# A change to a kernel

A Trainium2 kernel in raw Bass. Each change is traced through the code before it is run; then its result is given, and at the end why.

## The inputs

From the reference program:

~~~python
D_MODEL = 1024
BATCH = 1
SEQ = 512
DEPTH = 1
DEC_BATCH = 8
DEC_SEQ = 4
PAST_LEN = 2048
PAGE_SIZE = 128
SSD_HEADS = 8
SSD_HEAD_DIM = 64
SSD_INNER = SSD_HEADS * SSD_HEAD_DIM
SSD_GROUPS = 2
SSD_STATE = 128
SSD_CONV = 4
SSD_CHUNK = 128
CONV_DIM = SSD_INNER + 2 * SSD_GROUPS * SSD_STATE
ATT_HEADS = 8
ATT_HEAD_DIM = 64
ATT_INNER = ATT_HEADS * ATT_HEAD_DIM
IDX_HEADS = 8
IDX_DIM = 64
TOPK_MAX = 256
Q_BLOCK = 128
N_BUCKETS = 32
MAX_DISTANCE = 128
MEM_TOKENS = 256
MEM_HEADS = 4
MEM_HEAD_DIM = 128
MEM_INNER = MEM_HEADS * MEM_HEAD_DIM
PEER_HEADS = 8
PEER_KEYS = 128
PEER_EXPERTS = PEER_KEYS * PEER_KEYS
PEER_HALF = 128
PEER_QDIM = 2 * PEER_HALF
PEER_TOPK = 16
PEER_BLOCK = 128
MIX_WIDTH = SSD_INNER + ATT_INNER
IN_SPLITS = (SSD_INNER, CONV_DIM, SSD_HEADS, ATT_INNER, ATT_INNER, ATT_INNER, IDX_HEADS * IDX_DIM, IDX_DIM, IDX_HEADS)
IN_COLS = sum(IN_SPLITS)
ALPHA = (2.0 * DEPTH) ** 0.25
BETA = (8.0 * DEPTH) ** -0.25
LN_EPS = 1e-5
~~~

The reference program's inputs, by name, type and shape:

~~~text
x_prompt: float32 [1, 512, 1024]
mem_prompt: float32 [1, 256, 1024]
x_sample: float32 [8, 4, 1024]
cache_k: float32 [161, 128, 8, 64]
cache_v: float32 [161, 128, 8, 64]
cache_kidx: float32 [161, 128, 64]
cache_mem_k: float32 [8, 256, 4, 128]
cache_mem_v: float32 [8, 256, 4, 128]
state_ssm: float32 [8, 8, 64, 128]
state_conv: float32 [8, 3, 1024]
page_table: int32 [8, 16]
w_in: float32 [1024, 3664]
conv_w: float32 [4, 1024]
conv_b: float32 [1024]
dt_bias: float32 [8]
a_log: float32 [8]
d_skip: float32 [8]
ssd_norm_w: float32 [512]
rel_bias: float32 [32, 8]
w_out: float32 [1024, 1024]
ln1_g: float32 [1024]
ln1_b: float32 [1024]
w_cq: float32 [1024, 512]
w_ck: float32 [1024, 512]
w_cv: float32 [1024, 512]
w_co: float32 [512, 1024]
ln2_g: float32 [1024]
ln2_b: float32 [1024]
peer_wq: float32 [1024, 2048]
peer_subkeys: float32 [8, 2, 128, 128]
peer_u: float32 [16384, 1024]
peer_v: float32 [16384, 1024]
ln3_g: float32 [1024]
ln3_b: float32 [1024]
~~~

## The kernel

This version passes the check below. Parts that the changes do not touch are left out, as marked.

~~~python
from contextlib import ExitStack
import numpy as np
import concourse.bass as bass
from concourse import mybir
F32 = mybir.dt.float32
F32R = mybir.dt.float32r
I32 = mybir.dt.int32
U32 = mybir.dt.uint32
ALU = mybir.AluOpType
ACT = mybir.ActivationFunctionType
AX_X = mybir.AxisListType.X
P = 128
D = 1024
KD = D // P
SEQ, NB, TS = 512, 8, 4
NS = NB * TS
NT = SEQ + NS
HALF = NT // 2
NTILE = SEQ // P + 1
STILE = NTILE - 1
H, HD = 8, 64
# ... lines 22 to 24 left out
NKEY = PAST + NS
NBUCKET = 32
KV_RING = 2 + NB // 2
MH, MD, MEM = 4, 128, 256
# ... lines 29 to 36 left out
B_XBC, B_Q, B_K, B_QI, B_KI, NBLK = 0, 8, 12, 16, 20, 21
# ... lines 38 to 44 left out
def rows(t):
    return P if t < STILE else NS
def cols(t):
    return slice(t * P, t * P + rows(t))
# ... lines 49 to 54 left out
    def __call__(self, ins, sem=None):
        sem = self.own if sem is None else sem
# ... lines 57 to 60 left out
        self.nc, self.A = nc, A
        self.stack, self.sems = ExitStack(), []
        self.psum = self.stack.enter_context(nc.psum_tensor("psum", [P, 8, 512], F32))
        self.bank = [self.psum[:, i] for i in range(8)]
    def kiS(self, b):
        return self.kvring[HD * (b % 2):HD * (b % 2) + HD, 2 + b // 2]
    def pair(self, i):
        return self.psum[:, 2 * i:2 * i + 2, 0:HALF]
    def keep(self, stack, name, shape, side="left"):
        return stack.enter_context(self.nc.sbuf_tensor(name, shape, F32, side=side))
    def sem(self, name, software_dma=False):
        s = self.nc.alloc_semaphore(name)
        if not software_dma:
            self.sems.append(s)
        return s
# ... lines 76 to 84 left out
            def _(pool):
                for lo, hi in spans:
                    pool.sem_clear(range(lo, hi))
# ... lines 88 to 90 left out
def stage_project(c):
    nc, A, bank = c.nc, c.A, c.bank
    RING = 4
    with ExitStack() as es:
        def sb(name, shape, dt=F32):
            return es.enter_context(nc.sbuf_tensor(name, shape, dt))
# ... lines 97 to 107 left out
        row_mm, row_ev = c.sem("row_mm"), c.sem("row_ev")
        pad_done, store = c.sem("pad_done"), c.sem("proj_store", True)
        kst = [c.sem(f"krow_store{i}", True) for i in range(2)]
        NROW = 3 * NTILE
        with nc.Block() as block:
# ... lines 113 to 126 left out
            def _(pe):
                pe.wait_ge(x_in, 16)
                for j in range(NBLK):
# ... lines 130 to 143 left out
                    if B_K < j <= B_QI:
# ... lines 145 to 147 left out
                        for t in range(NTILE):
                            dst = bank[4 + j % 2][:, t * P:(t + 1) * P] if t < STILE else bank[6 + j % 2][0:NS, 0:P]
# ... lines 150 to 170 left out
            def _(act):
                for j in range(NBLK):
# ... lines 173 to 182 left out
                    if j < B_K:
                        dst = c.qT[:, j - B_Q]
                    elif j < B_QI:
                        dst = c.kT[:, j - B_K]
                    elif j < B_KI:
                        dst = c.qiT[:, j - B_QI]
                    else:
                        dst = c.kiT[:]
# ... lines 191 to 193 left out
                for i in range(3):
                    for t in range(NTILE):
                        act.wait_ge(row_mm, n + 1)
                        dst = (c.z, c.v, c.small)[i]
# ... lines 198 to 217 left out
            def _(pool):
# ... lines 219 to 222 left out
                for j in range(B_K, B_QI):
                    pool.wait_ge(k_ev, j - B_K + 1)
                    o = (j - B_K) * P
                    pool.dma_start(A["k_p"].rearrange("(t p) n -> p t n", p=P)[:, :, o:o + P],
                                   krow[:, j % 2, 0:STILE]).then_inc(kst[j % 2], 16)
                    pool.dma_start(A["k_s"][:, o:o + P], krow[0:NS, j % 2, STILE]).then_inc(kst[j % 2], 16)
                pool.wait_ge(row_ev, NROW)
                pool.dma_start(A["v_p"].rearrange("(t p) n -> p t n", p=P), c.v[:, 0:STILE]).then_inc(store, 16)
                pool.dma_start(A["v_s"], c.v[0:NS, STILE]).then_inc(store, 16)
                pool.dma_start(A["kidx_p"].rearrange("(t p) n -> p t n", p=P),
                               c.small[:, 0:STILE, S_KI:S_KI + HD]).then_inc(store, 16)
                pool.dma_start(A["kidx_s"], c.small[0:NS, STILE, S_KI:S_KI + HD]).then_inc(store, 16)
                pool.wait_ge(store, 16 * (1 + NB + 4))
                pool.wait_ge(kst[0], 64)
                pool.wait_ge(kst[1], 64)
def stage_ssd(c):
    nc, A, bank = c.nc, c.A, c.bank
    with ExitStack() as es:
        def sb(name, shape, dt=F32):
            return es.enter_context(nc.sbuf_tensor(name, shape, dt))
# ... lines 243 to 248 left out
        u, w1, w2 = sb("sp_u", [P, NTILE, H]), sb("sp_1", [P, NTILE, H]), sb("sp_2", [P, NTILE, H])
# ... lines 250 to 254 left out
        hT = sb("stateT", [P, 512])
        rms = sb("rms", [P, 4])
        CTm = sb("CTm", [P, 2, NB, NS])
        stT = sb("stT", [P, NB, 512])
        stN = sb("stN", [P, NB, 4, P])
        aexp64 = sb("aexp64", [NS, H, HD])
# ... lines 261 to 266 stand in the diff
        names = ("dt_pre", "dt_e", "tr_mm", "tr_ev", "a_ready", "cum_mm", "seg_pre", "decay", "ea_pre", "ea_done",
                 "m_ready", "y_mm", "y_done", "sz_done", "rms_pre", "rms_sqrt", "yn_ready", "ynT_mm", "ynT_ev",
                 "xdd_ready", "st_mm", "h_ready", "ho_mm", "ho_ev", "ns_mm", "ns_ev", "eD_mm", "eD_done", "ctm")
        s = {n: c.sem("ssd_" + n) for n in names}
        store = c.sem("ssd_store")
        vec = lambda name, n=P: c.vecs[0:n, VEC[name][0]:VEC[name][0] + VEC[name][1]]
        def by_head(ap, n, width=HD):
            return ap.unsqueeze(2).to_broadcast([n, H, width])
        with nc.Block() as block:
            @block.sync
# ... lines 277 to 291 stand in the diff
                    sample = t == STILE
                    tri = c.tri if not sample else c.triS
                    if t:
# ... lines 295 to 297 left out
                    for k in range(6):
                        dst = bank[0][0:n, k * P:(k + 1) * P] if k < 4 else bank[1][0:n, (k - 4) * P:(k - 3) * P]
                        ins = nc.tensor.transpose(dst, xbcT[:, k, cols(t)], c.ident[:])
                    ins.then_inc(s["tr_mm"], 1)
# ... lines 302 to 316 left out
                    if sample:
                        pe.wait_ge(st_in, 32)
# ... lines 319 to 340 left out
                pe.wait_ge(s["h_ready"], STILE)
# ... lines 342 to 344 left out
                pe.wait_ge(s["xdd_ready"], NTILE)
# ... lines 346 to 357 left out
            @block.scalar
            def _(act):
                link = Link(act, a_own)
# ... lines 361 to 372 stand in the diff
                for t in range(NTILE):
                    n = rows(t)
                    act.wait_ge(s["seg_pre"], t + 1)
                    nc.scalar.activation(seg[0:n, :, 0:n], seg[0:n, :, 0:n], ACT.Exp).then_inc(s["decay"], 1)
                    nc.scalar.activation(ea[0:n, :], acum[0:n, :], ACT.Exp).then_inc(s["ea_done"], 1)
                    nc.scalar.activation(dte[0:n, :], dte[0:n, :], ACT.Exp).then_inc(s["ea_done"], 1)
                    nc.scalar.activation(edl[0:n, :], last_[0:n, :], ACT.Exp).then_inc(s["ea_done"], 1)
# ... lines 380 to 382 left out
                    nc.scalar.activation(c.mixedT[:, 0:4, cols(t)],
                                         bank[1][:, 0:4 * n].rearrange("p (k n) -> p k n", k=4),
                                         ACT.Copy).then_inc(s["ynT_ev"], 1)
                act.wait_ge(s["ho_mm"], 1)
                nc.scalar.activation(ssmo[:], bank[3][:].rearrange("p (k n) -> p k n", k=4),
                                     ACT.Copy).then_inc(s["ho_ev"], 1)
                act.wait_ge(s["eD_mm"], 1)
                nc.scalar.activation(eD[:], bank[2][:, 64:64 + 4 * NB].rearrange("p (k b) -> p k b", k=4),
                                     ACT.Exp).then_inc(s["eD_done"], 1)
            @block.vector
            def _(dve):
# ... lines 394 to 441 left out
                for t in range(NTILE):
                    n = rows(t)
                    sample = t == STILE
# ... lines 445 to 511 left out
def stage_dsa_prompt(c):
    nc, A, bank = c.nc, c.A, c.bank
# ... lines 514 to 516 left out
    with ExitStack() as es:
        def sb(name, shape, dt=F32):
            return es.enter_context(nc.sbuf_tensor(name, shape, dt))
# ... lines 520 to 529 left out
        L = sb("logits", [P, 2, SEQ])
        E = sb("probs", [P, 2, SEQ])
        PT = sb("probsT", [P, 2, NTP, P])
        mx, den, rden = sb("mx", [P, H]), sb("den", [P, H]), sb("rden", [P, H])
        o = sb("att", [P, 512])
        scratch = nc.dram_tensor("bias_scratch", [P, H * 3 * P], F32, kind="Internal").ap()
        pt = c.ptab
# ... lines 537 to 540 left out
        with nc.Block() as block:
# ... lines 542 to 620 left out
            def _(act):
# ... lines 622 to 630 left out
                def attend(t):
                    nk = (t + 1) * P
                    for h in range(H):
# ... lines 634 to 637 left out
                        nc.scalar.activation(E[:, h % 2, 0:nk], L[:, h % 2, 0:nk], ACT.Exp, bias=mx[:, h:h + 1],
                                             accum_out=den[:, h:h + 1]).then_inc(s["exp"], 1)
# ... lines 640 to 718 left out
def stage_dsa_sample(c):
    nc, A, bank = c.nc, c.A, c.bank
    HT = H * TS
    HB = NB // 2
    NKC = PAST // 512
# ... lines 724 to 726 left out
    pt, ring = c.ptab, c.kvring
    with ExitStack() as es:
        def sb(name, shape, dt=F32):
            return es.enter_context(nc.sbuf_tensor(name, shape, dt))
# ... lines 731 to 737 left out
        rS = sb("reluS", [HT, NKEY])
# ... lines 739 to 747 left out
        omask = sb("omask", [HT, 512])
        tsum = sb("tsum", [HT, TS])
        wmask = sb("wmask", [HT, NB, NS])
        Q = sb("Qblk", [P, 2, HB, 4, P])
        Qall = sb("Qall", [P, 2, 4, P])
# ... lines 753 to 759 stand in the diff
        s = {n: c.sem("dsas_" + n, n == "swap_in") for n in names}
        kv_in = [c.sem(f"kv_in{i}") for i in range(RING)]
        kv_used = c.sem("kv_used")
# ... lines 763 to 765 left out
        with nc.Block() as block:
            @block.sync
            def _(sp):
                for dst, src in ((relb, "rel_bias"), (oh, "bucket_past"), (ohn, "bucket_new"),
                                 (exp_rows, "expand_rows"), (hmask, "head_mask"), (omask, "out_mask"),
                                 (tsel, "t_sel"), (tsum, "t_sum"), (wmask, "w_mask")):
                    sp.dma_start(dst[:], A[src]).then_inc(s["c_in"], 16)
# ... lines 773 to 788 left out
            def _(pool):
                for lo in (0, HD):
                    pool.dma_start(swapped[lo:lo + HD], c.qiT[HD - lo:P - lo, :, SEQ:NT]).then_inc(s["swap_in"], 16)
                pool.wait_ge(s["swap_in"], 32)
            @block.scalar
            def _(act):
# ... lines 795 to 803 left out
                for q in range(NKC + 1):
                    w = 512 if q < NKC else NS
                    src = bank[q] if q < NKC else bank[7]
# ... lines 807 to 816 left out
                for g in range(2):
                    act.wait_ge(s["max"], g + 1)
                    for q in range(NKC + 1):
                        part = L[:, g, q * 512:q * 512 + (512 if q < NKC else NS)]
                        nc.scalar.activation(part, part, ACT.Exp, bias=ngm[:, g:g + 1],
                                             accum_out=den[:, g, q:q + 1]).then_inc(s["exp"], 1)
# ... lines 823 to 998 left out
                    link(V.tensor_scalar(L[:, g], L[:, g], rden[:, g:g + 1], None, ALU.mult), s["prob"])
# ... lines 1000 to 1006 left out
def layer_norm(c, link, r, mv, n, gb, out, pre, sqrt_done, count, done):
    V = c.nc.vector
    for q in range(2):
        link(V.bn_stats(mv[0:n, 6 * q:6 * q + 6], r[0:n, q * 512:(q + 1) * 512]))
    link(V.bn_aggr(mv[0:n, 12:14], mv[0:n, 0:12]))
    link(V.tensor_scalar(mv[0:n, 14:15], mv[0:n, 13:14], EPS, None, ALU.add), pre)
    link.eng.wait_ge(sqrt_done, count)
    link(V.reciprocal(mv[0:n, 15:16], mv[0:n, 14:15]))
    link(V.tensor_scalar(r[0:n, :], r[0:n, :], mv[0:n, 12:13], mv[0:n, 15:16], ALU.subtract, ALU.mult))
    link(V.tensor_tensor(r[0:n, :], r[0:n, :], gb[0:n, 0], ALU.mult))
    link(V.tensor_tensor(out[0:n, :], r[0:n, :], gb[0:n, 1], ALU.add), done)
def stage_mix(c):
    nc, A, bank = c.nc, c.A, c.bank
    with ExitStack() as es:
        def sb(name, shape, dt=F32):
            return es.enter_context(nc.sbuf_tensor(name, shape, dt))
# ... lines 1023 to 1025 left out
        mv = sb("mv", [P, 16])
        gb = sb("ln1", [P, 2, D])
        s = {n: c.sem("mix_" + n) for n in ("in", "mm", "res", "pre", "sqrt", "h", "tr_mm", "tr")}
        d_own = c.sem("mix_dve")
        with nc.Block() as block:
            @block.sync
            def _(sp):
                sp.dma_start(w[:], A["w_out"]).then_inc(s["in"], 16)
                sp.dma_start(x[:, 0:STILE], A["x_rows"][0:SEQ].rearrange("(t p) n -> p t n", p=P)).then_inc(s["in"], 16)
                sp.dma_start(x[0:NS, STILE], A["x_rows"][SEQ:NT]).then_inc(s["in"], 16)
                sp.dma_start(gb[:], A["ln1"].to_broadcast([P, 2, D])).then_inc(s["in"], 16)
            @block.tensor
            def _(pe):
# ... lines 1039 to 1048 left out
                for t in range(NTILE):
                    if t >= 2:
                        pe.wait_ge(s["res"], t - 1)
# ... lines 1052 to 1060 left out
            def _(act):
                for t in range(NTILE):
                    n = rows(t)
                    act.wait_ge(s["pre"], t + 1)
                    nc.scalar.activation(mv[0:n, 14:15], mv[0:n, 14:15], ACT.Sqrt).then_inc(s["sqrt"], 1)
                    act.wait_ge(s["tr_mm"], t + 1)
                    nc.scalar.activation(c.hT[:, 0:4, cols(t)], bank[4][:, 0:4 * n].rearrange("p (k n) -> p k n", k=4),
                                         ACT.Copy)
                    nc.scalar.activation(c.hT[:, 4:8, cols(t)], bank[5][:, 0:4 * n].rearrange("p (k n) -> p k n", k=4),
                                         ACT.Copy).then_inc(s["tr"], 1)
            @block.vector
            def _(dve):
# ... lines 1073 to 1075 left out
                for t in range(NTILE):
                    n = rows(t)
                    dve.wait_ge(s["mm"], t + 1)
                    for q in range(2):
                        cs = slice(q * 512, (q + 1) * 512)
                        link(V.scalar_tensor_tensor(r[0:n, t % 2, cs], x[0:n, t, cs], ALPHA,
                                                    bank[2 * (t % 2) + q][0:n, :], ALU.mult, ALU.add),
                             s["res"] if q else None)
                    layer_norm(c, link, r[:, t % 2], mv, n, gb, c.h[:, t], s["pre"], s["sqrt"], t + 1,
# ... lines 1085 to 1119 stand in the diff
                        sp.wait_ge(s["ks_used"], b - 1)
                    sp.dma_start(mkS[:, b % 2], A["cmkT"][b]).then_inc(s[f"ks{b % 2}"], 16)
                for b in range(NB):
# ... lines 1123 to 1186 stand in the diff
                                                       PT[:, h, m, 0:n], start=m == 0, stop=m == 1)
                    else:
                        for b in range(NB):
                            pe.wait_ge(s[f"vs{b % 2}"], 16 * (b // 2 + 1))
                            for h in range(MH):
                                for m in range(2):
                                    ins = nc.tensor.matmul(bank[4][:, h * n + b * TS:h * n + (b + 1) * TS],
                                                           mvS[:, b % 2, m, h * P:(h + 1) * P],
                                                           PT[:, h, m, b * TS:(b + 1) * TS], start=m == 0, stop=m == 1)
# ... lines 1196 to 1278 stand in the diff
    RING = 3
    with ExitStack() as es:
        def sb(name, shape, dt=F32):
            return es.enter_context(nc.sbuf_tensor(name, shape, dt))
        wq = sb("wq", [P, RING, KD, P])
        sk = sb("subkeys", [P, NJ, NKEYS])
        qp = sb("qp", [P, 2, NT])
        S = sb("S", [P, NTILE, NJ * NKEYS])
# ... lines 1287 to 1296 left out
        res = sb("res", [P, 3, P])
        sk_in, q_mm, q_ev = c.sem("sk_in"), c.sem("rq_mm"), c.sem("rq_ev")
# ... lines 1299 to 1303 left out
        with nc.Block() as block:
            @block.sync
            def _(sp):
                sp.dma_start(sk[:], A["subkeysT"]).then_inc(sk_in, 16)
                for j in range(NJ):
                    if j >= RING:
                        sp.wait_ge(q_mm, j - RING + 1)
                    sp.dma_start(wq[:, j % RING], A["wq_blk"][j]).then_inc(wq_in[j % RING], 16)
            @block.tensor
            def _(pe):
                pe.sem_inc(res_mm, 1)
                pe.wait_ge(sk_in, 16)
                def scores(j):
# ... lines 1317 to 1319 left out
                    for t in range(NTILE):
                        dst = bank[4 + j % 2][:, t * P:(t + 1) * P] if t < STILE else bank[6 + j % 2][0:NS, 0:P]
# ... lines 1322 to 1420 left out
GS = 4
NG = NKEYS // GS
TB = 64
# ... lines 1424 to 1426 left out
def stage_gates(c):
    nc, A, bank = c.nc, c.A, c.bank
    with ExitStack() as es:
        def sb(name, shape, dt=F32):
            return es.enter_context(nc.sbuf_tensor(name, shape, dt))
# ... lines 1432 to 1447 left out
            def _(dve):
                def body(tok, n, at, b, u):
                    dve.wait_ge(g_mm, n + 1)
                    for q, (hot, ready) in enumerate(((raw_j, rj_ready), (hot_i, hi_ready))):
                        nc.vector.tensor_tensor(hot[:, u], c.iota[:].unsqueeze(1).to_broadcast([P, 4, P]),
                                                c.slots[:, 1 - q, bass.ds(tok, 4)].unsqueeze(2).to_broadcast([P, 4, P]),
                                                ALU.is_equal).then_inc(ready, 1)
                for _ in rounds(dve, body):
                    pass
            @block.gpsimd
            def _(pool):
                def body(tok, n, at, b, u):
                    pool.wait_ge(rj_ready, n + 1)
                    nc.gpsimd.tensor_tensor(hot_j[:, u], raw_j[:, u],
                                            c.slots[:, 2, bass.ds(tok, 4)].unsqueeze(2).to_broadcast([P, 4, P]),
                                            ALU.mult).then_inc(hj_ready, 1)
                for _ in rounds(pool, body):
                    pass
# ... lines 1466 to 1479 left out
            def _(act):
                act.sem_inc(g_ev, 2)
                def body(tok, n, at, b, u):
                    act.wait_ge(g_mm, n + 3)
                    nc.scalar.activation(G[:, b % 2, :, bass.ds(at, 4)].rearrange("p j t -> p t j"),
                                         bank[u][:].rearrange("p (t j) -> p t j", t=4), ACT.Copy).then_inc(g_ev, 1)
                for b, _ in rounds(act, body):
                    if b + 1 < len(blocks) and b >= 1:
                        act.wait_ge(stored[(b + 1) % 2], 16 * ((b - 1) // 2 + 1))
# ... lines 1489 to 1506 left out
def stage_experts(c):
    nc, A, bank = c.nc, c.A, c.bank
    with ExitStack() as es:
        def sb(name, shape, dt=F32):
            return es.enter_context(nc.sbuf_tensor(name, shape, dt))
# ... lines 1512 to 1532 left out
        with nc.Block() as block:
            @block.sync
            def _(sp):
                def body(g, p, last):
                    for j in range(GS):
                        n = g * GS + j
                        sp.wait_ge(u_split, n + 1)
                        src = A["uT"][bass.ds(n, 1)] if not isinstance(n, int) else A["uT"][n:n + 1]
                        sp.dma_start(u[:, j % 2], src.rearrange("a p k n -> p (a k) n")).then_inc(u_in[j % 2], 16)
                loop(sp, body)
# ... lines 1543 to 1626 left out
            def _(pe):
# ... lines 1628 to 1630 left out
                def body(g, p, last):
                    for j in range(GS):
# ... lines 1633 to 1635 left out
                        for q in range(2):
                            dst, cs = c.pair(j % 2)[:, q], slice(q * HALF, (q + 1) * HALF)
# ... lines 1638 to 1642 left out
                    for k in range(KD):
                        pe.wait_ge(y_added, g * KD + k + 1)
                        for q in range(2):
                            dst, cs = c.pair(2 + k % 2)[:, q], slice(q * HALF, (q + 1) * HALF)
# ... lines 1647 to 1655 left out
def stage_finish(c):
    nc, A, bank = c.nc, c.A, c.bank
    with ExitStack() as es:
        def sb(name, shape, dt=F32):
            return es.enter_context(nc.sbuf_tensor(name, shape, dt))
        r = sb("resid3", [P, D])
        out = sb("yout", [P, NTILE, D])
        st = sb("mv3", [P, 16])
        gb = sb("ln3", [P, 2, D])
        s = {n: c.sem("fin_" + n) for n in ("gb", "mm", "res", "pre", "sqrt", "out", "store")}
        d_own = c.sem("fin_dve")
        with nc.Block() as block:
            @block.tensor
            def _(pe):
                for t in range(NTILE):
                    n = rows(t)
                    if t >= 2:
                        pe.wait_ge(s["res"], t - 1)
                    for k in range(KD):
                        ins = nc.tensor.transpose(bank[2 * (t % 2) + k // 4][0:n, (k % 4) * P:(k % 4 + 1) * P],
                                                  c.hT[:, k, cols(t)], c.ident[:])
                    ins.then_inc(s["mm"], 1)
            @block.scalar
            def _(act):
                for t in range(NTILE):
                    n = rows(t)
                    act.wait_ge(s["pre"], t + 1)
                    nc.scalar.activation(st[0:n, 14:15], st[0:n, 14:15], ACT.Sqrt).then_inc(s["sqrt"], 1)
# ... lines 1684 to 1697 left out
            def _(sp):
                sp.dma_start(gb[:], A["ln3"].to_broadcast([P, 2, D])).then_inc(s["gb"], 16)
                for t in range(NTILE):
                    sp.wait_ge(s["out"], t + 1)
                    dst = A["y_p"][t * P:(t + 1) * P] if t < STILE else A["y_s"]
                    sp.dma_start(dst, out[0:rows(t), t]).then_inc(s["store"], 16)
                sp.wait_ge(s["store"], 16 * NTILE)
def stage_constants(c):
    nc, A = c.nc, c.A
    names = list(c.const)
    const_in = c.sem("const_in")
    with nc.Block() as block:
        @block.sync
        def _(sp):
            for name in names:
                sp.dma_start(c.const[name][:], A["k_" + name]).then_inc(const_in, 16)
            sp.dma_start(c.vecs[:], A["vecs"].to_broadcast([P, NVEC])).then_inc(const_in, 16)
            sp.wait_ge(const_in, 16 * (len(names) + 1))
def build(nc, A, upto=99, dump=None):
    c = Ctx(nc, A)
    with c.stack, ExitStack() as right:
        c.ident = c.keep(c.stack, "ident", [P, P])
        c.iota = c.keep(c.stack, "iota", [P, P])
        c.tri = c.keep(c.stack, "tri", [P, P])
        c.low = c.keep(c.stack, "low", [P, P])
        c.lowneg = c.keep(c.stack, "lowneg", [P, P])
        c.ones = c.keep(c.stack, "ones", [P, P])
        c.triS = c.keep(c.stack, "triS", [NS, NS])
        c.lowS = c.keep(c.stack, "lowS", [NS, NS])
        c.lowSneg = c.keep(c.stack, "lowSneg", [NS, NS])
        c.onesS = c.keep(c.stack, "onesS", [NS, NS])
        c.bsel = c.keep(c.stack, "bsel", [NS, NB])
        c.bcol = c.keep(c.stack, "bcol", [P, NB, NS])
# ... lines 1731 to 1736 stand in the diff
                c.qT = c.keep(att, "qT", [P, 4, NT])
                c.kT = c.keep(att, "kT", [P, 4, NT])
                c.qiT = c.keep(att, "qiT", [P, 4, NT])
                c.kiT = c.keep(att, "kiT", [P, NT])
                c.v = c.keep(att, "v", [P, NTILE, 512])
                c.small = c.keep(att, "small", [P, NTILE, NSMALL])
                with ExitStack() as ssd:
                    c.convin_p = c.keep(ssd, "convin_p", [P, KD, SEQ + 3])
                    c.convin_s = c.keep(ssd, "convin_s", [P, KD, NB, TS + 3])
                    c.z = c.keep(ssd, "z", [P, NTILE, 512])
# ... lines 1747 to 1750 left out
                c.ptab = att.enter_context(nc.sbuf_tensor("ptab", [1, NB * NPAGE], I32))
                c.kvring = c.keep(att, "kvring", [P, KV_RING, 4 * 512])
# ... lines 1753 to 1759 left out
            c.h = c.keep(right, "h", [P, NTILE, D], "right")
            c.hT = c.keep(right, "hT", [P, KD, NT], "right")
            stage_mix(c)
# ... lines 1763 to 1768 stand in the diff
            c.slots = c.keep(routed, "slots", [P, 3, NT], "right")
            stage_route(c)
            if dump and upto <= 7:
# ... lines 1772 to 1775 left out
def shape_constants():
# ... lines 1777 to 1804 left out
    half = NB // 2
# ... lines 1806 to 1870 left out
def kernel(**inputs):
# ... lines 1872 to 1874 left out
    arrays, A = {}, {}
    for name, a in layouts({k: np.asarray(v) for k, v in inputs.items()}).items():
        arrays[f"in_{name}"] = a
        A[name] = nc.dram_tensor(f"in_{name}", a.shape, mybir.dt.from_np(a.dtype), kind="ExternalInput").ap()
    for name, shape in OUTPUTS.items():
        A[name] = nc.dram_tensor(f"out_{name}", shape, F32, kind="ExternalOutput").ap()
    A["gates"] = nc.dram_tensor("gate_table", [NG, P, GCOL], F32, kind="Internal").ap()
# ... lines 1882 to 1884 left out
~~~

## The check

Each version is built for the chip and then run in the instruction-level simulator with its race detector on. The run must end, and the outputs must be finite and agree with the reference within bounds. A version can fail by a data race, a semaphore race, a deadlock, NaN or inf, wrong values, a read of memory that it has not written, or a refusal by the build. The simulator fills memory that was never written with NaN and refuses most reads of bytes that still belong to an earlier tile.

## Change 1, to the kernel above

~~~diff
--- before.py
+++ after.py
@@ -261,6 +261,11 @@
         xddm = sb("xddm", [NS, NB, 512])
         eD = sb("eD", [P, 4, NB])
         ssmo = sb("ssmo", [P, 4, P])
+        memT = stT[:, 0:4].rearrange("p a n -> p (a n)").rearrange("p (k m) -> p k m", k=KD)
+        mvT, mko = stT[:, 4].rearrange("p (a m) -> p a m", a=2), stT[:, 5:7]
+        wkv = stN[:, 0:6].rearrange("p b k n -> p (b k n)").rearrange("p (r k n) -> p r k n", r=3, k=KD)
+        mem_in, wkv_in = c.sem("mem_in"), [c.sem(f"wkv_in{i}") for i in range(3)]
+        mT_mm, mT_ev, mrow_mm, mrow_ev = (c.sem("mem_" + n) for n in ("T_mm", "T_ev", "row_mm", "row_ev"))
         conv_in, st_in = c.sem("ssd_in"), c.sem("state_in")
         conv_done, xbc_ready = c.sem("conv_done"), c.sem("xbc_ready")
         d_own, a_own = c.sem("ssd_dve"), c.sem("ssd_act")
@@ -277,15 +282,47 @@
             def _(sp):
                 sp.dma_start(convw[:], A["conv_w"]).then_inc(conv_in, 16)
                 sp.dma_start(convb[:], A["conv_b"]).then_inc(conv_in, 16)
+                sp.dma_start(memT[:], A["memT"]).then_inc(mem_in, 16)
+                for j in range(2 * MH):
+                    if j >= 3:
+                        sp.wait_ge(mT_mm, j - 2)
+                    src = A["w_ck" if j < MH else "w_cv"][:, :, (j % MH) * P:(j % MH + 1) * P]
+                    sp.dma_start(wkv[:, j % 3], src).then_inc(wkv_in[j % 3], 16)
+                sp.wait_ge(mrow_ev, 2 * MH)
+                sp.dma_start(A["memk_p"].rearrange("(k p) n -> p k n", p=P), mko[:]).then_inc(store, 16)
+                sp.dma_start(A["memv_p"].rearrange("(k p) n -> p k n", p=P), c.mv[:]).then_inc(store, 16)
+                sp.wait_ge(store, 32)
                 sp.dma_start(stT[:], A["state_ssmT"]).then_inc(st_in, 16)
                 sp.dma_start(stN[:], A["state_ssm"]).then_inc(st_in, 16)
                 sp.wait_ge(s["ho_ev"], 1)
                 sp.dma_start(A["ssm_p"].rearrange("(k p) n -> p k n", p=P), ssmo[:]).then_inc(store, 16)
                 sp.wait_ge(s["ns_ev"], NB)
                 sp.dma_start(A["ssm_s"].rearrange("b (k p) n -> p b k n", p=P), stN[:]).then_inc(store, 16)
-                sp.wait_ge(store, 32)
+                sp.wait_ge(store, 64)
             @block.tensor
             def _(pe):
+                pe.wait_ge(mem_in, 16)
+                def mem_rows(j):
+                    pe.wait_ge(mT_ev, j + 1)
+                    if j >= 2:
+                        pe.wait_ge(mrow_ev, j - 1)
+                    src = c.mkT[:, j] if j < MH else mvT[:, j % 2]
+                    for m in range(2):
+                        ins = nc.tensor.transpose(bank[2 + j % 2][:, m * P:(m + 1) * P], src[:, m * P:(m + 1) * P],
+                                                  c.ident[:])
+                    ins.then_inc(mrow_mm, 1)
+                for j in range(2 * MH):
+                    pe.wait_ge(wkv_in[j % 3], 16 * (j // 3 + 1))
+                    if j >= 2:
+                        pe.wait_ge(mT_ev, j - 1)
+                    for k in range(KD):
+                        ins = nc.tensor.matmul(bank[j % 2][:, 0:MEM], wkv[:, j % 3, k], memT[:, k],
+                                               start=k == 0, stop=k == KD - 1)
+                    ins.then_inc(mT_mm, 1)
+                    if j:
+                        mem_rows(j - 1)
+                mem_rows(2 * MH - 1)
+                pe.wait_ge(mrow_ev, 2 * MH)
                 pe.wait_ge(xbc_ready, 2 * KD)
                 for t in range(NTILE):
                     n = rows(t)
@@ -361,12 +398,25 @@
                 act.wait_ge(s["dt_pre"], 1)
                 link(nc.scalar.activation(negA[:], vec("a_log"), ACT.Exp), s["dt_e"])
                 link(nc.scalar.activation(u[:], w1[:], ACT.Exp), s["dt_e"])
+                def mem_row(j):
+                    act.wait_ge(mrow_mm, j + 1)
+                    dst = (mko if j < MH else c.mv)[:, :, (j % MH) * P:(j % MH + 1) * P]
+                    nc.scalar.activation(dst, bank[2 + j % 2][:, 0:MEM].rearrange("p (m n) -> p m n", m=2),
+                                         ACT.Copy).then_inc(mrow_ev, 1)
                 for k in range(KD):
+                    act.wait_ge(mT_mm, k + 1)
+                    if k >= MH + 2:
+                        act.wait_ge(mrow_mm, k - 1)
+                    nc.scalar.activation(c.mkT[:, k] if k < MH else mvT[:, k % 2], bank[k % 2][:, 0:MEM],
+                                         ACT.Copy).then_inc(mT_ev, 1)
+                    if k:
+                        mem_row(k - 1)
                     act.wait_ge(conv_done, 2 * (k + 1))
                     nc.scalar.activation(xbcT[:, k, 0:SEQ], acc[:, k % 2, 0:SEQ], ACT.Silu,
                                          bias=convb[:, k:k + 1]).then_inc(xbc_ready, 1)
                     nc.scalar.activation(xbcT[:, k, SEQ:NT], acc[:, k % 2, SEQ:NT], ACT.Silu,
                                          bias=convb[:, k:k + 1]).then_inc(xbc_ready, 1)
+                mem_row(2 * MH - 1)
                 for t in range(NTILE):
                     n = rows(t)
                     nc.scalar.activation(c.z[0:n, t], c.z[0:n, t], ACT.Silu).then_inc(s["sz_done"], 1)
@@ -753,7 +803,7 @@
         PT = sb("PTS", [P, NPAGE + 1, P])
         mx, ngm, den = sb("mxS", [P, 2, NKC + 1]), sb("ngm", [P, 2]), sb("denS", [P, 2, NKC + 1])
         dsum, rden = sb("dsum", [P, 2]), sb("rdenS", [P, 2])
-        Om = sb("Om", [HT, 2, 512])
+        Om = rS[:, 0:1024].rearrange("r (a n) -> r a n", a=2)
         names = ("c_in", "swap_in", "wx", "wv_mm", "q_ready", "w_ready", "idx_mm", "relu",
                  "sel_mm", "sc_ready", "mask", "rb", "qblk", "log_mm", "logit", "mask_mm", "masked", "max", "exp",
                  "prob", "tr_mm", "pt", "pv_mm", "om", "ot_mm", "ot")
@@ -1085,35 +1135,40 @@
                                s["h"])
 def stage_memory(c):
     nc, A, bank = c.nc, c.A, c.bank
+    mkT, mv_ = c.mkT, c.mv
     with ExitStack() as es:
         def sb(name, shape, dt=F32):
             return es.enter_context(nc.sbuf_tensor(name, shape, dt))
-        wck, wcv, wcq = sb("w_ck", [P, KD, 512]), sb("w_cv", [P, KD, 512]), sb("w_cq", [P, KD, 512])
+        wcq = sb("w_cq", [P, KD, 512])
         wco = sb("w_co", [P, MH, D])
-        memT = sb("memT", [P, KD, MEM])
-        mkT, mv_ = sb("mkT", [P, MH, MEM]), sb("mv_rows", [P, 2, 512])
-        mko = sb("mk_rows", [P, 2, 512])
         mkS, mvS = sb("mkS", [P, 2, MH, MEM]), sb("mvS", [P, 2, 2, 512])
         q = sb("q_mem", [P, MH, NT])
         qm = sb("qm", [P, MH, NB, NS])
-        Pm = sb("p_mem", [P, MH, MEM])
+        Pm = sb("p_mem", [P, 2, MH, MEM])
         PT = sb("pT_mem", [P, MH, 2, P])
         oT = sb("oT_mem", [P, MH, P])
-        mx, den, rden = sb("mx_m", [P, MH]), sb("den_m", [P, MH]), sb("rden_m", [P, MH])
+        mx, den, rden = sb("mx_m", [P, 2, MH]), sb("den_m", [P, 2, MH]), sb("rden_m", [P, MH])
         r = sb("resid2", [P, D])
         st = sb("mv2", [P, 16])
         gb = sb("ln2", [P, 2, D])
-        names = ("in", "kv_mm", "kv_ev", "mko", "q_mm", "q_ev", "qm", "log_mm", "max", "exp", "prob", "trp_mm", "pt",
+        names = ("wco", "q_mm", "q_ev", "qm", "log_mm", "max", "exp", "prob", "trp_mm", "pt",
                  "o_mm", "oT", "co_mm", "res", "pre", "sqrt", "h", "tr_mm", "tr", "ks0", "ks1", "vs0", "vs1", "vs_used",
-                 "ks_used", "store", "gb")
-        s = {n: c.sem("mem_" + n, n == "store") for n in names}
+                 "ks_used", "gb")
+        s = {n: c.sem("mem_" + n) for n in names}
+        wcq_in = [c.sem(f"wcq_in{h}") for h in range(MH)]
         d_own = c.sem("mem_dve")
         SCALE = MD ** -0.5
+        ORDER = [0, STILE] + list(range(1, STILE))
+        def logit_bank(t, h):
+            if t < STILE:
+                return bank[h // 2][:, (h % 2) * MEM:(h % 2 + 1) * MEM]
+            return bank[h if h < 2 else h + 4][0:NS, 0:MEM]
         with nc.Block() as block:
             @block.sync
             def _(sp):
-                for dst, src in ((memT, "memT"), (wck, "w_ck"), (wcv, "w_cv"), (wcq, "w_cq"), (wco, "w_co")):
-                    sp.dma_start(dst[:], A[src]).then_inc(s["in"], 16)
+                for h in range(MH):
+                    sp.dma_start(wcq[:, :, h * P:(h + 1) * P], A["w_cq"][:, :, h * P:(h + 1) * P]).then_inc(wcq_in[h], 16)
+                sp.dma_start(wco[:], A["w_co"]).then_inc(s["wco"], 16)
                 sp.dma_start(gb[:], A["ln2"].to_broadcast([P, 2, D])).then_inc(s["gb"], 16)
                 for b in range(NB):
                     if b >= 2:
@@ -1123,64 +1178,64 @@
                     if b >= 2:
                         sp.wait_ge(s["vs_used"], b - 1)
                     sp.dma_start(mvS[:, b % 2], A["cmv"][b].rearrange("(k p) n -> p k n", p=P)).then_inc(s[f"vs{b % 2}"], 16)
-            @block.gpsimd
-            def _(pool):
-                pool.wait_ge(s["mko"], 4)
-                pool.dma_start(A["memk_p"].rearrange("(k p) n -> p k n", p=P), mko[:]).then_inc(s["store"], 16)
-                pool.dma_start(A["memv_p"].rearrange("(k p) n -> p k n", p=P), mv_[:]).then_inc(s["store"], 16)
-                pool.wait_ge(s["store"], 32)
             @block.tensor
             def _(pe):
-                pe.wait_ge(s["in"], 80)
-                for i in range(4):
-                    for k in range(KD):
-                        ins = nc.tensor.matmul(bank[i][:], memT[:, k, (i % 2) * P:(i % 2 + 1) * P],
-                                               (wck, wcv)[i // 2][:, k], start=k == 0, stop=k == KD - 1)
-                    ins.then_inc(s["kv_mm"], 1)
                 for h in range(MH):
-                    for k in range(KD):
-                        ins = nc.tensor.matmul(bank[4 + h // 2][:, (h % 2) * MEM:(h % 2 + 1) * MEM],
-                                               wck[:, k, h * P:(h + 1) * P], memT[:, k], start=k == 0, stop=k == KD - 1)
-                    ins.then_inc(s["kv_mm"], 1)
-                pe.wait_ge(s["mko"], 4)
-                for h in range(MH):
+                    pe.wait_ge(wcq_in[h], 16)
                     if h >= 2:
                         pe.wait_ge(s["q_ev"], h - 1)
-                    for k in range(KD):
-                        nc.tensor.matmul(bank[h % 2][:], wcq[:, k, h * P:(h + 1) * P], c.hT[:, k, 0:SEQ],
-                                         start=k == 0, stop=k == KD - 1)
-                    for k in range(KD):
-                        ins = nc.tensor.matmul(bank[2 + h % 2][:, 0:NS], wcq[:, k, h * P:(h + 1) * P],
-                                               c.hT[:, k, SEQ:NT], start=k == 0, stop=k == KD - 1)
+                    for half in range(2):
+                        for k in range(KD):
+                            ins = nc.tensor.matmul(c.pair(h % 2)[:, half], wcq[:, k, h * P:(h + 1) * P],
+                                                   c.hT[:, k, half * HALF:(half + 1) * HALF],
+                                                   start=k == 0, stop=k == KD - 1)
                     ins.then_inc(s["q_mm"], 1)
                 pe.wait_ge(s["q_ev"], MH)
-                pe.wait_ge(s["kv_ev"], 4)
-                for t in range(NTILE):
-                    n = rows(t)
-                    sample = t == STILE
-                    if not sample:
+                def logits(i):
+                    t = ORDER[i]
+                    if i:
+                        pe.wait_ge(s["exp"], MH * i)
+                    if t < STILE:
                         for h in range(MH):
-                            ins = nc.tensor.matmul(bank[h // 2][:, (h % 2) * MEM:(h % 2 + 1) * MEM], q[:, h, cols(t)],
-                                                   mkT[:, h], start=True, stop=True)
+                            ins = nc.tensor.matmul(logit_bank(t, h), q[:, h, cols(t)], mkT[:, h],
+                                                   start=True, stop=True)
                     else:
                         pe.wait_ge(s["qm"], 1)
                         for b in range(NB):
                             pe.wait_ge(s[f"ks{b % 2}"], 16 * (b // 2 + 1))
                             for h in range(MH):
-                                ins = nc.tensor.matmul(bank[h if h < 2 else h + 4][0:NS, 0:MEM],
-                                                       qm[:, h, b], mkS[:, b % 2, h],
+                                ins = nc.tensor.matmul(logit_bank(t, h), qm[:, h, b], mkS[:, b % 2, h],
                                                        start=b == 0, stop=b == NB - 1)
                             if b < NB - 1:
                                 ins.then_inc(s["ks_used"], 1)
                     ins.then_inc(s["log_mm"], 1)
-                    pe.wait_ge(s["prob"], t + 1)
+                def transposes(i):
+                    t = ORDER[i]
+                    n = rows(t)
+                    pe.wait_ge(s["h"], i + 1)
+                    if i == 0:
+                        pe.wait_ge(s["exp"], 2 * MH)
+                    for k in range(KD):
+                        ins = nc.tensor.transpose(bank[(4, 7)[k // 4]][:, (k % 4) * n:(k % 4 + 1) * n],
+                                                  c.h[0:n, t, k * P:(k + 1) * P], c.ident[0:n, 0:n])
+                    ins.then_inc(s["tr_mm"], 1)
+                logits(0)
+                for i, t in enumerate(ORDER):
+                    n = rows(t)
+                    if i + 1 < NTILE:
+                        logits(i + 1)
+                    pe.wait_ge(s["prob"], i + 1)
+                    if i:
+                        pe.wait_ge(s["pt"], 2 * i)
                     for h in range(MH):
                         for m in range(2):
                             ins = nc.tensor.transpose(bank[2 + m][:, h * n:(h + 1) * n],
-                                                      Pm[0:n, h, m * P:(m + 1) * P], c.ident[0:n, 0:n])
+                                                      Pm[0:n, i % 2, h, m * P:(m + 1) * P], c.ident[0:n, 0:n])
                     ins.then_inc(s["trp_mm"], 1)
-                    pe.wait_ge(s["pt"], 2 * (t + 1))
-                    if not sample:
+                    pe.wait_ge(s["pt"], 2 * (i + 1))
+                    if i >= 2:
+                        pe.wait_ge(s["tr"], i - 1)
+                    if t < STILE:
                         for h in range(MH):
                             for m in range(2):
                                 ins = nc.tensor.matmul(bank[4][:, h * P:(h + 1) * P], mv_[:, m, h * P:(h + 1) * P],
@@ -1196,83 +1251,101 @@
                             if b < NB - 1:
                                 ins.then_inc(s["vs_used"], 1)
                     ins.then_inc(s["o_mm"], 1)
-                    pe.wait_ge(s["oT"], t + 1)
+                    pe.wait_ge(s["oT"], i + 1)
+                    if i == 0:
+                        pe.wait_ge(s["wco"], 16)
+                        pe.wait_ge(s["exp"], 2 * MH)
+                    else:
+                        pe.wait_ge(s["res"], i)
                     for half in range(2):
                         for h in range(MH):
                             ins = nc.tensor.matmul(bank[5 + half][0:n, :], oT[:, h, 0:n],
                                                    wco[:, h, half * 512:(half + 1) * 512], start=h == 0, stop=h == MH - 1)
                     ins.then_inc(s["co_mm"], 1)
-                    pe.wait_ge(s["h"], t + 1)
-                    for k in range(KD):
-                        ins = nc.tensor.transpose(bank[(4, 7)[k // 4]][:, (k % 4) * n:(k % 4 + 1) * n],
-                                                  c.h[0:n, t, k * P:(k + 1) * P], c.ident[0:n, 0:n])
-                    ins.then_inc(s["tr_mm"], 1)
-                    pe.wait_ge(s["tr"], t + 1)
+                    if i:
+                        transposes(i - 1)
+                pe.wait_ge(s["tr"], NTILE - 1)
+                transposes(NTILE - 1)
             @block.scalar
             def _(act):
-                act.wait_ge(s["kv_mm"], 4 + MH)
-                for h in range(MH):
-                    nc.scalar.activation(mkT[:, h], bank[4 + h // 2][:, (h % 2) * MEM:(h % 2 + 1) * MEM],
-                                         ACT.Copy).then_inc(s["kv_ev"], 1)
                 for h in range(MH):
                     act.wait_ge(s["q_mm"], h + 1)
-                    nc.scalar.activation(q[:, h, 0:SEQ], bank[h % 2][:], ACT.Copy)
-                    nc.scalar.activation(q[:, h, SEQ:NT], bank[2 + h % 2][:, 0:NS], ACT.Copy).then_inc(s["q_ev"], 1)
-                for t in range(NTILE):
+                    nc.scalar.activation(q[:, h].rearrange("p (c t) -> p c t", c=2), c.pair(h % 2),
+                                         ACT.Copy).then_inc(s["q_ev"], 1)
+                def exps(i):
+                    n = rows(ORDER[i])
+                    act.wait_ge(s["max"], i + 1)
+                    if i >= 2:
+                        act.wait_ge(s["trp_mm"], i - 1)
+                    for h in range(MH):
+                        nc.scalar.activation(Pm[0:n, i % 2, h], logit_bank(ORDER[i], h), ACT.Exp,
+                                             bias=mx[0:n, i % 2, h:h + 1], scale=SCALE,
+                                             accum_out=den[0:n, i % 2, h:h + 1]).then_inc(s["exp"], 1)
+                def store_hT(i):
+                    n = rows(ORDER[i])
+                    act.wait_ge(s["tr_mm"], i + 1)
+                    for half in range(2):
+                        ins = nc.scalar.activation(c.hT[:, 4 * half:4 * half + 4, cols(ORDER[i])],
+                                                   bank[(4, 7)[half]][:, 0:4 * n].rearrange("p (k n) -> p k n", k=4),
+                                                   ACT.Copy)
+                    ins.then_inc(s["tr"], 1)
+                exps(0)
+                for i, t in enumerate(ORDER):
                     n = rows(t)
-                    act.wait_ge(s["max"], t + 1)
-                    for h in range(MH):
-                        src = bank[h // 2][:, (h % 2) * MEM:(h % 2 + 1) * MEM] if t < STILE else \
-                            bank[h if h < 2 else h + 4][0:NS, 0:MEM]
-                        nc.scalar.activation(Pm[0:n, h], src, ACT.Exp, bias=mx[0:n, h:h + 1], scale=SCALE,
-                                             accum_out=den[0:n, h:h + 1]).then_inc(s["exp"], 1)
-                    act.wait_ge(s["trp_mm"], t + 1)
+                    if i + 1 < NTILE:
+                        exps(i + 1)
+                    act.wait_ge(s["trp_mm"], i + 1)
+                    if i:
+                        act.wait_ge(s["o_mm"], i)
                     for m in range(2):
                         nc.scalar.activation(PT[:, :, m, 0:n], bank[2 + m][:, 0:MH * n].rearrange(
                             "p (h n) -> p h n", h=MH), ACT.Copy).then_inc(s["pt"], 1)
-                    act.wait_ge(s["o_mm"], t + 1)
+                    act.wait_ge(s["o_mm"], i + 1)
+                    if i:
+                        act.wait_ge(s["co_mm"], i)
                     nc.scalar.activation(oT[:, :, 0:n], bank[4][:, 0:MH * n].rearrange("p (h n) -> p h n", h=MH),
                                          ACT.Copy).then_inc(s["oT"], 1)
-                    act.wait_ge(s["pre"], t + 1)
+                    if i:
+                        store_hT(i - 1)
+                    act.wait_ge(s["pre"], i + 1)
                     nc.scalar.activation(st[0:n, 14:15], st[0:n, 14:15], ACT.Sqrt).then_inc(s["sqrt"], 1)
-                    act.wait_ge(s["tr_mm"], t + 1)
-                    nc.scalar.activation(c.hT[:, 0:4, cols(t)], bank[4][:, 0:4 * n].rearrange("p (k n) -> p k n", k=4),
-                                         ACT.Copy)
-                    nc.scalar.activation(c.hT[:, 4:8, cols(t)], bank[7][:, 0:4 * n].rearrange("p (k n) -> p k n", k=4),
-                                         ACT.Copy).then_inc(s["tr"], 1)
+                store_hT(NTILE - 1)
             @block.vector
             def _(dve):
                 V = nc.vector
                 link = Link(dve, d_own)
-                dve.wait_ge(s["gb"], 16)
-                for i in range(4):
-                    dve.wait_ge(s["kv_mm"], i + 1)
-                    link(V.tensor_copy((mko, mv_)[i // 2][:, i % 2], bank[i][:]), s["mko"])
                 dve.wait_ge(s["q_ev"], MH)
+                def softmax(i):
+                    t = ORDER[i]
+                    n, m, Pt = rows(t), mx[:, i % 2], Pm[:, i % 2]
+                    dve.wait_ge(s["log_mm"], i + 1)
+                    if t < STILE:
+                        for half in range(2):
+                            link(V.reduce_max(m[:, 2 * half:2 * half + 2],
+                                              bank[half][:].rearrange("p (h m) -> p h m", h=2), AX_X))
+                    else:
+                        for h in range(MH):
+                            link(V.reduce_max(m[0:n, h:h + 1], logit_bank(t, h), AX_X))
+                    link(V.tensor_scalar(m[0:n, :], m[0:n, :], -SCALE, None, ALU.mult), s["max"])
+                    dve.wait_ge(s["exp"], MH * (i + 1))
+                    link(V.reciprocal(rden[0:n, :], den[0:n, i % 2]))
+                    link(V.tensor_tensor(Pt[0:n], Pt[0:n], rden[0:n, :].unsqueeze(2).to_broadcast([n, MH, MEM]),
+                                         ALU.mult), s["prob"])
+                softmax(0)
                 for h in range(MH):
                     link(V.tensor_tensor(qm[:, h], q[:, h, SEQ:NT].unsqueeze(1).to_broadcast([P, NB, NS]), c.bcol[:],
                                          ALU.mult), s["qm"] if h == MH - 1 else None)
-                for t in range(NTILE):
+                dve.wait_ge(s["gb"], 16)
+                for i, t in enumerate(ORDER):
                     n = rows(t)
-                    dve.wait_ge(s["log_mm"], t + 1)
-                    if t < STILE:
-                        for half in range(2):
-                            link(V.reduce_max(mx[:, 2 * half:2 * half + 2],
-                                              bank[half][:].rearrange("p (h m) -> p h m", h=2), AX_X))
-                    else:
-                        for h in range(MH):
-                            link(V.reduce_max(mx[0:n, h:h + 1], bank[h if h < 2 else h + 4][0:NS, 0:MEM], AX_X))
-                    link(V.tensor_scalar(mx[0:n, :], mx[0:n, :], -SCALE, None, ALU.mult), s["max"])
-                    dve.wait_ge(s["exp"], MH * (t + 1))
-                    link(V.reciprocal(rden[0:n, :], den[0:n, :]))
-                    link(V.tensor_tensor(Pm[0:n], Pm[0:n], rden[0:n, :].unsqueeze(2).to_broadcast([n, MH, MEM]),
-                                         ALU.mult), s["prob"])
-                    dve.wait_ge(s["co_mm"], t + 1)
+                    if i + 1 < NTILE:
+                        softmax(i + 1)
+                    dve.wait_ge(s["co_mm"], i + 1)
                     for half in range(2):
                         cs = slice(half * 512, (half + 1) * 512)
                         link(V.scalar_tensor_tensor(r[0:n, cs], c.h[0:n, t, cs], ALPHA, bank[5 + half][0:n, :],
                                                     ALU.mult, ALU.add), s["res"] if half else None)
-                    layer_norm(c, link, r, st, n, gb, c.h[:, t], s["pre"], s["sqrt"], t + 1, s["h"])
+                    layer_norm(c, link, r, st, n, gb, c.h[:, t], s["pre"], s["sqrt"], i + 1, s["h"])
 def stage_route(c):
     nc, A, bank = c.nc, c.A, c.bank
     NJ = 2 * PH
@@ -1731,6 +1804,9 @@
         c.vecs = c.keep(c.stack, "vecs", [P, NVEC])
         c.const = {"ident": c.ident, "iota": c.iota, "tri": c.tri, "low": c.low, "lowneg": c.lowneg, "ones": c.ones, "triS": c.triS, "lowS": c.lowS, "lowSneg": c.lowSneg, "onesS": c.onesS, "bsel": c.bsel, "bcol": c.bcol}
         stage_constants(c)
+        memory = ExitStack()
+        c.stack.enter_context(memory)
+        c.mkT, c.mv = c.keep(memory, "mkT", [P, MH, MEM]), c.keep(memory, "mv_rows", [P, 2, 512])
         with ExitStack() as mid:
             c.mixedT = c.keep(mid, "mixedT", [P, KD, NT])
             with ExitStack() as att:
@@ -1763,6 +1839,7 @@
         if dump and upto <= 5:
             return dump(c)
         stage_memory(c)
+        memory.close()
         if dump and upto <= 6:
             return dump(c)
         with ExitStack() as routed:
~~~

### Trace

1. Hunks in the diff's order.
 - stage_ssd buffers: `memT`, `mvT`, `mko` are views of `stT`, `wkv` is a view of `stN`; eight new semaphores.
 - ssd sync: loads `memT`, runs a three-slot `wkv` ring, stores `memk_p` and `memv_p`, and only then loads the state; the final `store` wait becomes 64.
 - ssd tensor: eight projections in banks 0/1 and row transposes in banks 2/3.
 - ssd scalar: `mem_row` and mT copies woven into the conv loop.
 - stage_dsa_sample: `Om` becomes a view of `rS`.
 - stage_memory: the K/V projection and the Pool block go; `ORDER` puts the sample tile second; `Pm`, `mx`, `den` get two slots; logits, exps, transposes and hT stores are pipelined; `wcq` arrives in four pieces.
 - build: `c.mkT` and `c.mv` (4 KiB each) live from after the constants to the end of stage_memory.

2. Do the views fit? `stT` is [128, 8, 512]. `stT[:, 0:4]` has 2048 elements, equal to 8×256 for `memT`; `stT[:, 4]` has 512 = 2×256; `stT[:, 5:7]` is [128, 2, 512]. `stN[:, 0:6]` has 6×512 = 3072 = 3×8×128. The views are disjoint and start at partition 0. This closes.

3. Weight ring. `if j >= 3: sp.wait_ge(mT_mm, j - 2)`: j=3 waits for 1 (matmul 0 done, slot 0), j=7 waits for 5 (matmul 4 done, slot 1). The PE waits `wkv_in[j % 3]` for `16 * (j // 3 + 1)`: j=0 needs 16, j=3 needs 32, j=7 needs 48 on slot 1 (j = 1, 4, 7). One semaphore per slot, with a slot refilled only after the PE passed its wait, fits the warning of the Trainium skill (DMA: Bandwidth & Descriptors) about two transfers in flight on one semaphore. `memT` has its own `mem_in`.

4. Could the PE and ACT block each other? PE: matmul 0, matmul 1, `mem_rows(0)`, matmul 2 (needs mT_ev 1), `mem_rows(1)`, and so on. ACT k=0: mT_mm 1, copy, mT_ev 1, conv 0. ACT k=1: mT_mm 2, mT_ev 2, then `mem_row(0)` needs mrow_mm 1, which the PE gives after mT_ev 1. Middle, k=5: mT_mm 6, mT_ev 6, `mem_row(4)` needs mrow_mm 5; PE `mem_rows(4)` needs mT_ev 5 and mrow_ev 3, given at ACT k=3. k=6 reuses mvT slot 0 and waits mrow_mm 5, already met. Last: PE `mem_rows(7)` needs mT_ev 8 and mrow_ev 6; ACT k=7 sets mT_ev 8, then `mem_row(6)`, then conv, then `mem_row(7)`. No cycle. The DVE convolution side is left out, but no new wait was put there.

5. Bank and buffer reuse there. Bank j%2 is rewritten for j>=2 after `mT_ev >= j - 1`; banks 2/3 after `mrow_ev >= j - 1`. `pe.wait_ge(mrow_ev, 2 * MH)` orders the later uses of banks 0 to 3. mvT slot k%2 is rewritten at k=6 and 7 after `mrow_mm >= k - 1`, the transposes of k-2. ACT's PSUM reads are fp32, and the SBUF destinations are ordinary.

6. Are the values right? Stationary `wkv[:, j % 3, k]` [128, 128] and moving `memT[:, k]` [128, 256] give [d, mem]: exactly the form that `mkT[:, h]` had. The transpose gives [mem, d]; `dst[:, :, h*128:...]` from "p (m n) -> p m n" puts row m·128+p, column h·128+n. That matches the old `mko` and `mv_` rows.

7. Does the state load overwrite live views? It follows `mrow_ev >= 8`, which implies all eight matmuls and transposes, and `store >= 32`, which covers the read of `mko`. The store semaphore then grows to 64 through two later transfers, and the last wait takes all four. The PE's state use keeps `st_in` 32; DVE's uses of `stN` are in left-out lines, where any wait on `st_in` still means both loads. An early DVE wait on `st_in` cannot be excluded from the print, but nothing shown suggests it, since state enters only in the sample tile.

8. `Om = rS[:, 0:1024]...`: [32, 2, 512] on the same partitions, dtype and indexing. Could relu data still be unread? The lines that read `rS` are left out. The semaphore list places relu, sel_mm, sc_ready and mask ahead of log_mm, pv_mm and om. A mask derived from summed scores would put the last `rS` read ahead of the attention output. This rests on names, so a little doubt remains.

9. stage_memory start. `c.pair(h % 2)` uses banks 0,1 and 2,3, 272 columns each; h=2 waits q_ev 1. ACT writes `q[:, h]` as 2×272 = 544 = NT. After `q_ev >= 4`, all readers of the old `c.hT` are done, so the later hT stores are safe.

10. Logits by index i (tiles 0, 4, 1, 2, 3). `logits(1)` waits exp 4 and qm 1. DVE runs softmax(0), whose exp 4 comes from ACT `exps(0)`, then qm. No cycle. Sample logits use banks 0, 1, 6, 7. Bank 6 is next written by co of i=0, and bank 7 by `transposes(0)`; both come after `exp >= 8`. `logits(2)` also waits exp 8.

11. Slots of two. `exps(2)` writes Pm and den slot 0 after `max >= 3` and `trp_mm >= 1`: DVE's normalisation and reciprocal of i=0 precede that max, and the PE has read Pm slot 0. `mx` slot 0 is rewritten by softmax(2) after DVE waited exp 8, so ACT's bias reads are over. `PT` waits `o_mm >= i`, `oT` waits `co_mm >= i`.

12. Bank 4, used by both PV and hT transposes. i=0: PV, then oT 1. i=1: PV (bank free since oT 1), oT 2, co after res 1, then `transposes(0)`. i=2: PV waits tr 1. i=4: PV waits tr 3. Tail: tr 4, then `transposes(4)`. Bank 7 follows the same tr waits. Banks 5/6: co of i waits `res >= i`, so DVE's reads are over. Banks 2/3 wait `pt >= 2 * i`.

13. Deadlock in the steady loop, i=1. PE: logits(2), prob 2, transposes, pt 4, PV, oT 2, res 1, co, `transposes(0)` waiting h 1. DVE: layer_norm(0) finished (ACT gave sqrt 1 at the end of its i=0), then softmax(2), whose exps ACT issues first in i=1, then co_mm 2. ACT: exps(2), trp_mm 2, PT, o_mm 2, oT, `store_hT(0)`, pre 2. Each waits on something earlier. Last, i=4: ACT `store_hT(3)`, pre 5, Sqrt, `store_hT(4)`; PE's tail waits tr 4 and h 5. It drains.

14. K/V rings: ks_used and vs_used keep the old counts, and SP issues all ks first; the PE takes sample logits at i=1 before PV. The name "mem_in" is no longer used in stage_memory, so the new one does not clash. `memory.close()` comes when `mid` has closed and `c.h`, `c.hT` are on the right, so left-side order holds. Space grows by 8 KiB in the early stages, less 4 KiB in dsa_sample; totals cannot be formed from the print.

15. Weighing. No printed line yields a fault. The riskiest access is the state load over `memT` and `mko`, closed by `sp.wait_ge(mrow_ev, 2 * MH)` and `sp.wait_ge(store, 32)`. The remaining doubt is the unseen space total and the unseen `rS` readers. The forecast is a pass.

Verdict before the run: it passes the check (chance of passing: 86 in 100).

### Result

The version passed the check.

## Why change 1 passed

A near version was refused by the build:

~~~text
AssertionError: ran out of SBUF while allocating tensor wkv (dt.float32[128, 3, 8, 128]); need 12288B, have 6784B (base=222560, top=229344)
  line 1961, in kernel: build(nc, A)
  line 1827, in build: stage_ssd(c)
  line 264, in stage_ssd: wkv, memT = sb("wkv", [P, 3, KD, P]), sb("memT", [P, KD, MEM])
  line 242, in sb: return es.enter_context(nc.sbuf_tensor(name, shape, dt))
~~~

From that version to this one (the hunks that bear on the fault; 4 others are left out):

~~~diff
--- before.py
+++ after.py
@@ -262,6 +262,7 @@
         eD = sb("eD", [P, 4, NB])
         ssmo = sb("ssmo", [P, 4, P])
-        wkv, memT = sb("wkv", [P, 3, KD, P]), sb("memT", [P, KD, MEM])
-        mvT, mko = sb("mvT", [P, 2, MEM]), sb("mk_rows", [P, 2, 512])
+        memT = stT[:, 0:4].rearrange("p a n -> p (a n)").rearrange("p (k m) -> p k m", k=KD)
+        mvT, mko = stT[:, 4].rearrange("p (a m) -> p a m", a=2), stT[:, 5:7]
+        wkv = stN[:, 0:6].rearrange("p b k n -> p (b k n)").rearrange("p (r k n) -> p r k n", r=3, k=KD)
         mem_in, wkv_in = c.sem("mem_in"), [c.sem(f"wkv_in{i}") for i in range(3)]
         mT_mm, mT_ev, mrow_mm, mrow_ev = (c.sem("mem_" + n) for n in ("T_mm", "T_ev", "row_mm", "row_ev"))
@@ -284,7 +285,4 @@
                 sp.dma_start(memT[:], A["memT"]).then_inc(mem_in, 16)
                 for j in range(2 * MH):
-                    if j == 3:
-                        sp.dma_start(stT[:], A["state_ssmT"]).then_inc(st_in, 16)
-                        sp.dma_start(stN[:], A["state_ssm"]).then_inc(st_in, 16)
                     if j >= 3:
                         sp.wait_ge(mT_mm, j - 2)
@@ -294,4 +292,7 @@
                 sp.dma_start(A["memk_p"].rearrange("(k p) n -> p k n", p=P), mko[:]).then_inc(store, 16)
                 sp.dma_start(A["memv_p"].rearrange("(k p) n -> p k n", p=P), c.mv[:]).then_inc(store, 16)
+                sp.wait_ge(store, 32)
+                sp.dma_start(stT[:], A["state_ssmT"]).then_inc(st_in, 16)
+                sp.dma_start(stN[:], A["state_ssm"]).then_inc(st_in, 16)
                 sp.wait_ge(s["ho_ev"], 1)
                 sp.dma_start(A["ssm_p"].rearrange("(k p) n -> p k n", p=P), ssmo[:]).then_inc(store, 16)
~~~

SBUF space was the place to break. The near version allocated `wkv`, `memT`, `mvT` and `mko` beside the state tiles. The message gives base 222560 and top 229344, so 6784 bytes remain per partition, while `wkv` alone is 3·8·128·4 = 12288. The four need 26624 bytes together. The deciding rule is the allocator's limit, shown by the message.

The passing version takes no space for them. `memT` (8192), `mvT` (2048) and `mko` (4096) fill 14336 of the 16384 bytes of `stT`; `wkv` takes 12288 of the 16384 of `stN`.

That sharing is safe only if the state arrives last. The near version loaded `stT` and `stN` at `j == 3`, harmless in separate tiles. Here `sp.wait_ge(mrow_ev, 2 * MH)` proves that all eight projections and row transposes are done, and the new `sp.wait_ge(store, 32)` proves that the DMA has read `mko`; only then do the loads into `stT` and `stN` start. The early load together with the views was not run.

On a chip. No chip run of this version is shown, and a pass in the simulator leaves that open.

The trace in hindsight. The forecast was right. Steps 2 and 7 decided it: the views fit and do not overlap, and the state load follows the last reader. Step 14 left the space total open; the build settles it, and the message shows 6784 bytes free after `ssmo` in stage_ssd. Step 7's doubt about DVE's uses of `stN` and step 8's about the readers of `rS` rested on left-out lines; step 8 leaned on the order of semaphore names. In the simulator neither raised a fault.

To carry over. When new buffers are laid over existing tiles to save SBUF, check that each view fits, and that the load which refills the tile waits for every last reader of the view, outgoing DMAs included.
